# A change to a kernel

A Trainium2 kernel in raw Bass. Each change is traced through the code before it is run; then its result is given, and at the end why.

## The inputs

From the reference program:

~~~python
D_MODEL = 2048
BATCH = 1
SEQ = 512
DEPTH = 1
DEC_BATCH = 8
DEC_SEQ = 8
PAST_LEN = 2048
PAGE_SIZE = 128
ATT_HEADS = 16
ATT_HEAD_DIM = 64
D_ATT = ATT_HEADS * ATT_HEAD_DIM
Q_BLOCK = 128
D_SSM = D_MODEL
SSM_HEAD_DIM = 64
SSM_HEADS = D_SSM // SSM_HEAD_DIM
SSM_GROUPS = 8
SSM_STATE = 128
CONV_WIDTH = 4
CONV_DIM = D_SSM + 2 * SSM_GROUPS * SSM_STATE
SSD_CHUNK = 128
PEER_HEADS = 8
N_KEYS = 128
N_EXPERTS = N_KEYS * N_KEYS
PK_DIM = 256
PK_HALF = PK_DIM // 2
PK_TOPK = 16
PEER_BLOCK = 128
IN_SIZES = (D_ATT, D_ATT, D_ATT, ATT_HEADS, D_SSM, CONV_DIM, SSM_HEADS, D_MODEL, D_MODEL)
N_IN = 3 * D_ATT + ATT_HEADS + D_SSM + CONV_DIM + SSM_HEADS + 2 * D_MODEL
DEEPNORM_ALPHA = (2 * DEPTH) ** 0.25
DEEPNORM_BETA = (8 * DEPTH) ** -0.25
NORM_EPS = 1e-5
CACHE_FORGET_BIAS = 7.0
kernel_name = 'fox_mamba2_peer_hybrid_step'
~~~

The reference program's inputs, by name, type and shape:

~~~text
x_prompt: float32 [1, 512, 2048]
x_sample: float32 [8, 8, 2048]
cache_k: float32 [1, 160, 128, 16, 64]
cache_v: float32 [1, 160, 128, 16, 64]
cache_logf: float32 [1, 160, 128, 16]
state_ssm: float32 [1, 8, 32, 64, 128]
state_conv: float32 [1, 8, 3, 4096]
page_table: int32 [8, 16]
w_in: float32 [1, 2048, 13360]
b_fgate: float32 [1, 16]
conv_w: float32 [1, 4, 4096]
conv_b: float32 [1, 4096]
dt_bias: float32 [1, 32]
a_log: float32 [1, 32]
d_skip: float32 [1, 32]
ssm_norm_w: float32 [1, 2048]
w_br_att: float32 [1, 1024, 2048]
w_br_ssm: float32 [1, 2048, 2048]
w_out: float32 [1, 2048, 2048]
ln1_g: float32 [1, 2048]
ln1_b: float32 [1, 2048]
w_query: float32 [1, 2048, 2048]
sub_keys: float32 [1, 8, 2, 128, 128]
expert_u: float32 [1, 16384, 2048]
expert_v: float32 [1, 16384, 2048]
ln2_g: float32 [1, 2048]
ln2_b: float32 [1, 2048]
~~~

## The kernel

This version passes the check below. Parts that the changes do not touch are left out, as marked.

~~~python
from contextlib import ExitStack
import concourse.bass as bass
from concourse import mybir
F32 = mybir.dt.float32
F32R = mybir.dt.float32r
I32 = mybir.dt.int32
U32 = mybir.dt.uint32
ALU = mybir.AluOpType
ACT = mybir.ActivationFunctionType
AX = mybir.AxisListType.X
ds = bass.ds
P = 128
D = 2048
KT = D // P
TP, NB, TB = 512, 8, 8
TS = NB * TB
T = TP + TS
HALF = T // 2
AH, DH = 16, 64
DA = AH * DH
SH, SG, SR, SN = 32, 8, 4, 128
PAGES, PAGE = 16, 128
PH, NK, TOPK = 8, 128, 16
PICKS = PH * TOPK
ALPHA = 2.0 ** 0.25
# ... lines 26 to 32 stand in the diff
    def __init__(self, nc, ctx):
        self.nc, self.whole = nc, ctx
        self.ctx, self.sems = ExitStack(), []
    def pool_sem(self, name):
        return self.whole.enter_context(self.nc.semaphore(name))
    def sem(self, name):
        self.sems.append(self.ctx.enter_context(self.nc.semaphore(name)))
        return self.sems[-1]
    def run(self, stage, *args):
        self.last_ctx, self.last_sems = self.ctx, self.sems
        self.ctx, self.sems, self.held = ExitStack(), [], {}
        stage(self.nc, self, *args)
        self.last_ctx.close()
    def clear_last(self, pool):
        for s in self.last_sems:
            pool.sem_clear(s)
# ... lines 49 to 55 left out
    def hold(self, eng, name):
        if name not in self.held:
            self.held[name] = self.sem("held_" + name)
        eng.sem_inc(self.held[name], 1)
# ... lines 60 to 66 stand in the diff
    FIRST = 17
    SLOTS = 20
# ... lines 69 to 71 left out
    ROUNDS = (NT - FIRST) // SLOTS
# ... lines 73 to 78 stand in the diff
        xl = sb("a_xl", [P, KT, T], F32R)
        w = sb("a_w", [P, RING, KT * P])
# ... lines 81 to 88 left out
        w_in = [tl.sem(f"a_w_in{s}") for s in range(RING)]
        wh_out = tl.sem("a_wh_out")
        w_split = tl.sem("a_w_split")
        item_done = tl.sem("a_item_done")
        copied_a = tl.sem("a_copied_a")
        copied_v = tl.sem("a_copied_v")
        flight = tl.pool_sem("a_flight")
        stored = [tl.sem(f"a_stored{s}") for s in range(RING)]
# ... lines 97 to 99 left out
        spare = vout.rearrange("p b i n -> p (b i n)")
        m = sb("b_m", [64, T])
        e, u, l, c, cum, reset = [spare[0:64, i * T:(i + 1) * T] for i in range(6)]
        wf, ncum = e, u[0:AH, :]
        fac = spare[0:96, 6 * T:7 * T]
        facg = spare[:, 7 * T:7 * T + SG * 60].rearrange("p (g a q r) -> p g a q r", g=SG, a=5, q=3)
# ... lines 106 to 120 left out
        g_stored = tl.sem("b_stored")
# ... lines 122 to 127 left out
        sm = sb("d_sm", [P, 2, 4])
# ... lines 129 to 134 stand in the diff
        q_out = tl.sem("d_q_out")
# ... lines 136 to 147 left out
        stage = [flat(out[:, :, :]), flat(vout[:, 0, :, :]), flat(vout[:, 1, :, :]), flat(w[:, 2:4, :])]
        quarter = lambda x, q: x[:, 4 * q:4 * q + 4, :].rearrange("p k n -> p (k n)")
        def rounds(eng, body):
            for t in range(SLOTS):
                body(0, t)
            with eng.Fori(1, ROUNDS) as r:
                for t in range(SLOTS):
                    body(r, t)
        with nc.Block() as block:
            @block.sync
            def _(sp):
# ... lines 159 to 179 left out
                for k in range(2):
                    sp.dma_start(qa[DH + 1:DH + 2, k, :], io["ones_row"][:, 0:TP]).then_inc(d_const, 16)
# ... lines 182 to 195 stand in the diff
                    pe.wait_ge(w_split, it + 1)
                    if type(tau) is not int or tau >= 2:
                        pe.wait_ge(copied_a, tau - 1)
# ... lines 199 to 252 left out
                def body(r, t):
                    product(SLOTS * r + FIRST + t, SLOTS * r + FIRST + V_ITEMS + t, (FIRST + t) % 2, (FIRST + V_ITEMS + t) % 2)
                    s = step_of(t)
                    if s is not None:
                        scores(r, s)
                        if type(r) is not int or s >= 1:
                            turn(*back(r, s, 1))
                        if type(r) is not int or s >= 2:
                            values(*back(r, s, 2))
# ... lines 262 to 280 left out
            def _(act):
# ... lines 282 to 346 left out
                def copy_turned(r, s):
                    b = s % QB
                    n = (b + 1) * P
                    act.wait_ge(t_out, STEPS * r + s + 1)
# ... lines 351 to 356 stand in the diff
                    if s is not None and (type(r) is not int or r > 0 or s >= 1):
                        exps(*back(r, s, 1))
                    if not (last and t == SLOTS - 1):
                        split_late(*((r, t + 1) if t + 1 < SLOTS else (r + 1, 0)))
                    if s is not None and (type(r) is not int or r > 0 or s >= 2):
                        copy_turned(*back(r, s, 2))
                    if t % 5 == 3 and not (last and t == SLOTS - 2):
                        k = t // 5 + 1
# ... lines 365 to 370 stand in the diff
                    split_x(q)
# ... lines 372 to 399 left out
            def _(dve):
# ... lines 401 to 485 left out
                def output(h, k):
                    dve.wait_ge(pv_out, QB * h + QB)
# ... lines 488 to 493 stand in the diff
                    first = type(r) is int and r == 0
                    if s is not None and not (first and s == 0):
                        maximum(*back(r, s, 1))
                    if t % 5 == 0:
                        scale(4 * r + t // 5, t // 5, r)
                    if not (last and t == SLOTS - 1):
                        it = FIRST + V_ITEMS + t + 1
                        split(it, SLOTS * r + it + 1)
                    if s is not None and not (first and s == 0):
                        normalize(*back(r, s, 1))
# ... lines 504 to 509 stand in the diff
                split(1, 2)
                evict(0)
                dve.wait_ge(copied_a, 1)
# ... lines 513 to 520 left out
# ... lines 521 to 530 stand in the diff
                for t in range(SLOTS):
                    body(ROUNDS - 1, t, True)
# ... lines 533 to 536 left out
            def _(pool):
                def store(tau, r=0):
                    late = tau >= FIRST
                    pool.wait_ge(copied_a, SLOTS * r + tau + 1)
# ... lines 541 to 554 stand in the diff
                    tl.hold(pool, "a_pool")
# ... lines 556 to 565 stand in the diff
                        pool.wait_ge((v_copied_a, v_copied_v)[i % 2], (3, 2)[i % 2] * b + i // 2 + 1)
                        pool.dma_start(dr["v_tok"][t0 + skip:t0 + P, b * 512:b * 512 + 512], vout[skip:P, b, i, :]
# ... lines 568 to 583 stand in the diff
        pb = lambda n, s: ctx.enter_context(nc.psum_tensor(n, s, F32))
        ident = sb("c_ident", [P, P])
        mask_p = sb("c_mask_p", [P, P])
# ... lines 587 to 603 stand in the diff
        bmask = sb("c_bmask", [P, NB, P])
# ... lines 605 to 610 left out
        mo = sb("c_mo", [P, 2, T])
        ms = sb("c_ms", [P, T])
# ... lines 613 to 618 left out
# ... lines 619 to 632 stand in the diff
# ... lines 633 to 640 left out
        sel = sb("e_sel", [P, NB, HQ])
        maskn = sb("e_maskn", [P, TB])
# ... lines 643 to 653 stand in the diff
# ... lines 654 to 665 left out
# ... lines 666 to 685 stand in the diff
# ... lines 686 to 698 left out
        att_st = tl.sem("e_att_st")
# ... lines 700 to 713 stand in the diff
                        sp.dma_start(csb[:, g % 2, i, :], row.to_broadcast([P, T])).then_inc(loaded[g % 2], 16)
                def load_group(g):
                    k = g % 2
# ... lines 717 to 723 stand in the diff
                    sp.dma_start(kn[:, b % 2, :, :], dr["uT"][K0:K0 + 8, :, t0:t0 + TB].rearrange("a p n -> p a n")).then_inc(q_in[b % 2], 16)
                    sp.dma_start(ncn[:, b % 2, :], dr["ncum"][:, t0:t0 + TB]).then_inc(q_in[b % 2], 16)
# ... lines 726 to 732 stand in the diff
                sp.dma_start(tf[:, :, :], dr["facg"].rearrange("g p n -> p g n")).then_inc(const_in, 16)
# ... lines 734 to 739 left out
# ... lines 740 to 762 stand in the diff
# ... lines 763 to 765 left out
                    sp.dma_start(dr["attT"][:, :, TP + TB * g:TP + TB * g + TB].rearrange("a p n -> p a n"), oT[:, :, :]).then_inc(att_st, 16)
                    sp.wait_ge(group_done, g + 1)
# ... lines 768 to 781 stand in the diff
                        pool.wait_ge(k_used, n - RK + 1)
                    pool.indirect_dma_start(kr[:, n % RK, :], None, io["cache_k"],
                                            bass.IndirectOffsetOnAxis(ik[:, n:n + 1], axis=0)).then_inc(k_in[n % RK], 16)
                def page_v(b, c):
                    n = PAGES * b + c
                    if n >= RV:
# ... lines 788 to 800 stand in the diff
# ... lines 801 to 808 left out
# ... lines 809 to 838 stand in the diff
# ... lines 839 to 843 left out
                def before_matrix(g, c):
                    t0, n = CH[c]
# ... lines 846 to 867 left out
                def after_matrix(g, c):
                    t0, n = CH[c]
                    k, ck = g % 2, 5 * g + c
                    xc = xc2[:, k, :, :]
                    dve.wait_ge(y_out, ck + 1)
                    if c > 0:
                        v.tensor_tensor(t2[:, :, 0:n], p_o[:, :, 0:n], csj[:, k, :, t0:t0 + n], ALU.mult)
                        dve.drain()
# ... lines 876 to 882 stand in the diff
                            dve.wait_ge(h_st, 16 * (g - 1))
# ... lines 884 to 912 left out
                def normed(g):
                    dve.wait_ge(root_out, g + 1)
# ... lines 915 to 921 stand in the diff
                    if b:
                        dve.wait_ge(s_out, 4 * b)
# ... lines 924 to 934 stand in the diff
# ... lines 935 to 950 left out
                def outputs(b):
# ... lines 952 to 959 left out
# ... lines 960 to 983 stand in the diff
                    segments(g, 0)
# ... lines 985 to 992 stand in the diff
# ... lines 993 to 996 left out
# ... lines 997 to 1004 stand in the diff
# ... lines 1005 to 1011 left out
# ... lines 1012 to 1039 stand in the diff
                    k = g % 2
# ... lines 1041 to 1046 left out
                def decay(g, c):
# ... lines 1048 to 1054 stand in the diff
                        decay(g, c)
# ... lines 1056 to 1063 left out
                            decay(g, 4)
# ... lines 1065 to 1071 stand in the diff
                    if g < 7:
# ... lines 1073 to 1076 left out
            def _(pe):
                def tokens(g, c):
                    t0, n = CH[c]
# ... lines 1080 to 1086 stand in the diff
                    elif c:
# ... lines 1088 to 1092 left out
                def products(g, c):
# ... lines 1094 to 1099 left out
                    for j in range(2):
                        for i in range(2):
                            nc.tensor.matmul(p_y[:, j, 0:n], xpad[0:n, 2 * j + i, :], mm[0:n, 2 * j + i, 0:n],
# ... lines 1103 to 1108 stand in the diff
                                                        xc[:, 3, TP + TB * b:TP + TB * b + TB], start=True, stop=True)
# ... lines 1110 to 1135 left out
                def new_scores(b):
# ... lines 1137 to 1141 left out
                    nc.tensor.matmul(e_ps[:, 0, 0:TB], sel[0:AH, 0, :], ncn[:, b % 2, :], start=False, stop=True).then_inc(new_out, 1)
# ... lines 1143 to 1149 stand in the diff
                    for c in range(4 * u, 4 * u + 4):
# ... lines 1151 to 1223 left out
def front(nc, tl, io, dr):
# ... lines 1225 to 1227 left out
    RW = 3
# ... lines 1229 to 1233 left out
    with ExitStack() as ctx:
        place = lambda c, n, s, d=F32: c.enter_context(nc.sbuf_tensor(n, s, d))
        sb = lambda n, s: place(ctx, n, s)
# ... lines 1237 to 1257 left out
        gate, t2 = over(("f_gate", [P, 4, T]), ("f_t2", [P, T]))
# ... lines 1259 to 1268 left out
        const_in = tl.sem("f_const_in")
        gb_in = tl.sem("f_gb_in")
        w_in = [tl.sem(f"f_w_in{s}") for s in range(RW)]
        wh_out = tl.sem("f_wh_out")
        w_split = tl.sem("f_w_split")
# ... lines 1274 to 1401 left out
                def query(i):
                    m = i - Q1
                    g = m // NTL
                    lo, hi = COLS[g]
                    if m < 2:
                        pe.wait_ge(summed, (17, 20)[m])
                    if m >= 4:
                        pe.wait_ge(q_out, m - 3)
                    if m == 0:
                        pe.wait_ge(x1_split, 2)
                    if m == NTL:
                        pe.wait_ge(x1_split, 5)
                    for k in range(KT):
                        a, b = wh[:, i % 2, k * P:(k + 1) * P], wl[:, i % RW, k * P:(k + 1) * P]
                        xh, xl = x1h[g][:, k, :], x1l[:, k, lo:hi]
                        last = three(acc[:, m % 4, 0:hi - lo], ((a, xh), (a, xl), (b, xh)), k, 0, KT - 1)
                    last.then_inc(item_done, 1)
# ... lines 1419 to 1694 left out
def peer(nc, tl, io, dr):
    S = 2 * PH
# ... lines 1697 to 1707 left out
    with ExitStack() as ctx:
        sb = lambda n, s, d=F32: ctx.enter_context(nc.sbuf_tensor(n, s, d))
# ... lines 1710 to 1727 left out
        iota = sb("i_iota", [P, TOPK])
# ... lines 1729 to 1740 left out
        const_in = tl.sem("i_const_in")
# ... lines 1742 to 1771 left out
        slot = lambda j: place[j] % 2
        first_v = {0: P + HP, 4: 2 * P + HP, 1: 3 * P, 2: 4 * P, 3: 5 * P}
        h_flat = dr["Ha"].rearrange("a p n -> (a p n)").unsqueeze(1)
        with nc.Block() as block:
# ... lines 1776 to 1864 left out
                def gate(p):
                    j, n = ORDER[p], rows_of(ORDER[p])
                    act.wait_ge(best, p + 1)
                    nc.scalar.activation(gt[0:n, j, :], gt[0:n, j, :], ACT.Exp).then_inc(gate_e, 1)
# ... lines 1869 to 2126 left out
            def _(pool):
# ... lines 2128 to 2158 left out
                for p in range(2, 5):
                    j = ORDER[p]
                    for u in range(8):
                        nj, nu = (j, u + 1) if u < 7 else (j + 1, 0)
                        for k in range(UN):
                            if nj < 4:
                                pick(nj, UN * nu + k)
                            kk = UN * u + k
# ... lines 2167 to 2174 stand in the diff
    dr = dict(dr)
    dr["v_heads"] = dr["v_tok"].rearrange("t (h d) -> h t d", d=DH)
# ... lines 2177 to 2184 stand in the diff
    import numpy as np
# ... lines 2186 to 2194 left out
    w_in = a["w_in"][0]
    cut = np.cumsum([0, DA, DA, DA, AH, D, 4096, SH, D, D])
# ... lines 2197 to 2210 stand in the diff
    gate_par[32:64, 1] = a["a_log"][0]
# ... lines 2212 to 2215 left out
    cache_f = back(a["cache_logf"][0]).transpose(0, 2, 1).reshape(pool * AH, PAGE)
# ... lines 2217 to 2226 left out
    arrays = {
# ... lines 2228 to 2231 left out
# ... lines 2232 to 2238 stand in the diff
        "pages_by_head": np.repeat(a["page_table"][:, ::-1], AH, axis=0),
# ... lines 2240 to 2249 left out
    io = {n: nc.dram_tensor("in_" + n, w.shape, mb.dt.from_np(w.dtype), kind="ExternalInput").ap() for n, w in arrays.items()}
    dr = {n: nc.dram_tensor("out_" + n, s, F32, kind="ExternalOutput").ap() for n, s in OUTS.items()}
    dr.update({n: nc.dram_tensor("tmp_" + n, s, F32, kind="Internal").ap() for n, s in SCRATCH.items()})
# ... lines 2253 to 2255 left out
    kk = o["kT_out"].reshape(DA, T).T
# ... lines 2257 to 2264 stand in the diff
            c(ssm_p), c(conv[:3].reshape(1, 1, 3, 4096)),
            c(kk[TP:].reshape(1, NB, TB, AH, DH)), c(vv[TP:].reshape(1, NB, TB, AH, DH)), c(lf[TP:].reshape(1, NB, TB, AH)),
            c(ssm_s), c(conv[3:].reshape(1, NB, 3, 4096)))
~~~

## The check

Each version is built for the chip and then run in the instruction-level simulator with its race detector on. The run must end, and the outputs must be finite and agree with the reference within bounds. A version can fail by a data race, a semaphore race, a deadlock, NaN or inf, wrong values, a read of memory that it has not written, or a refusal by the build. The simulator fills memory that was never written with NaN and refuses most reads of bytes that still belong to an earlier tile. The race detector takes semaphore waits and drains, with what follows from them, as order. Queue order serves between TensorE's matmuls and transposes, except in the row-tile case below; on another engine it does not order a compute instruction's write after an earlier compute instruction's read, whatever the distance. It also counts as data races, when nothing orders them, two engines on one PSUM bank and 32-partition quadrant, reads included; two matmuls from different row tiles of one tiling mode into one bank and quadrant; and two Pool instructions in which different Q7 cores both read or both write the same 16 partitions, the cores being counted from each operand's start partition. A wait on an engine's compute instruction covers its earlier compute instructions. Most reads of SBUF or PSUM bytes last written under another tensor's name are refused, padding included.

## Change 1, to the kernel above

~~~diff
--- before.py
+++ after.py
@@ -26,7 +26,7 @@
 EPS = 1e-5
 NEG = -1e30
 LOW = -3.0e38
-MISC, Q0, K0, Z0, X0, B0, C0, GA0, GS0 = 0, 1, 9, 17, 33, 49, 57, 65, 81
+MISC, Q0, K0, X0, B0, C0, Z0, GA0, GS0 = 0, 1, 9, 17, 33, 41, 49, 65, 81
 NT = 97
 TT = [(i * P, min(P, T - i * P)) for i in range(5)]
 class Tools:
@@ -60,7 +60,7 @@
 def diagonal(ap, rows, width, blocks, start, size):
     v = ap.rearrange("p (j c) -> p j c", c=width + 2 * size)
     return v[rows[0]:rows[1], 0:blocks, start:start + size]
-def project_and_prompt(nc, tl, io, dr):
+def project_and_prompt(nc, tl, io, dr, rev, ik):
     RING = 4
     VB = KT // 4
     V_ITEMS = 2 * VB
@@ -73,6 +73,9 @@
     VT = [(t0 if n == P else T - P, P - n) for t0, n in TT]
     item_of = lambda tau: tau if tau == 0 else tau + V_ITEMS
     step_of = lambda t: None if t % 5 == 4 else 4 * (t // 5) + t % 5
+    CONV = [t for t in range(SLOTS) if t % 5 in (1, 3)]
+    PLAIN = [t for t in range(SLOTS) if t % 5 not in (1, 3)]
+    tile_of = lambda r, t: X0 + 8 * r + CONV.index(t) if t in CONV else Z0 + 12 * r + PLAIN.index(t)
     with ExitStack() as ctx:
         sb = lambda n, s, d=F32: ctx.enter_context(nc.sbuf_tensor(n, s, d))
         xh = sb("a_xh", [P, KT, T], F32R)
@@ -129,6 +132,28 @@
         o = sb("d_o", [DH, 2, TP])
         ident = sb("d_ident", [P, P])
         mask = sb("d_mask", [P, P])
+        with ExitStack() as below:
+            pg, lane, pf = [below.enter_context(nc.sbuf_tensor(*one)) for one in (
+                ("g_pg", [P, NB * PAGES], I32), ("g_lane", [P, NB * PAGES], I32), ("g_pf", [P, PAGES], I32))]
+        cv = sb("f_cv", [P, 2, T])
+        late = 7 * T + SG * 60
+        samp = spare[:, late:late + NB * (3 + TB)].rearrange("p (b t) -> p b t", t=3 + TB)
+        late = late + NB * (3 + TB)
+        tail = spare[:, late:late + 2 * (3 + 3 * NB)].rearrange("p (k n) -> p k n", k=2)
+        late = late + 2 * (3 + 3 * NB)
+        cp = spare[:, late:late + 4 * (5 + 3 * NB)].rearrange("p (k n) -> p k n", k=4)
+        cp_in = [tl.sem(f"f_cp_in{k}") for k in range(4)]
+        conv_sum = tl.sem("f_conv_sum")
+        conv_out = tl.sem("f_conv_out")
+        x_flight = tl.pool_sem("f_flight")
+        x_stored = tl.sem("f_stored")
+        il = sb("g_il", [P, PAGES], I32)
+        one = sb("g_one", [P, 1])
+        lf = spare[:, 0:PAGES * PAGE]
+        pg_in = tl.sem("g_pg_in")
+        lane_out = tl.sem("g_lane_out")
+        index_out = tl.sem("g_index_out")
+        lf_in = tl.pool_sem("g_lf_in")
         p_s, p_t, p_o = acc[:, 4:6, :], acc[:, 6, :], acc[:, 7, :]
         d_const = tl.sem("d_const_in")
         loaded = [tl.sem(f"d_loaded{k}") for k in range(2)]
@@ -182,14 +207,23 @@
                     sp.dma_start(ka[DH:DH + 1, k, :], io["ones_row"][:, 0:TP]).then_inc(d_const, 16)
                 for i in range(3, V_ITEMS):
                     load_v(i)
+                sp.dma_start(pg[:, :], io["pages"].rearrange("b c -> (b c)").unsqueeze(0).to_broadcast([P, NB * PAGES])
+                             ).then_inc(pg_in, 16)
+                sp.dma_start(pf[:, :], io["pages_by_head"]).then_inc(pg_in, 16)
                 for tau in range(1, FIRST):
                     load_tile(tau)
-                with sp.Fori(0, ROUNDS) as r:
-                    for t in range(SLOTS):
-                        it = FIRST + V_ITEMS + t
-                        sp.wait_ge(w_split, SLOTS * r + it - RING + 1)
-                        sp.dma_start(w[:, it % RING, :], io["w_in"][ds(SLOTS * r + FIRST + t, 1)].rearrange("a p k n -> (a p) (k n)")
-                                     ).then_inc(w_in[it % RING], 16)
+                def body(r, t):
+                    it = FIRST + V_ITEMS + t
+                    sp.wait_ge(w_split, SLOTS * r + it - RING + 1)
+                    sp.dma_start(w[:, it % RING, :], io["w_in"][ds(tile_of(r, t), 1)].rearrange("a p k n -> (a p) (k n)")
+                                 ).then_inc(w_in[it % RING], 16)
+                    if t in CONV:
+                        c = CONV.index(t)
+                        if type(r) is not int or c >= 4:
+                            sp.wait_ge(conv_sum, 8 * r + c - 3)
+                        sp.dma_start(cp[:, c % 4, :], io["conv_par"][ds(8 * r + c, 1)].rearrange("a p n -> (a p) n")
+                                     ).then_inc(cp_in[c % 4], 16)
+                rounds(sp, body)
             @block.tensor
             def _(pe):
                 def product(tau, it, slot, wslot):
@@ -351,6 +385,9 @@
                     if type(r) is not int or STEPS * r + s >= 2:
                         act.wait_ge(pv_out, STEPS * r + s - 1)
                     nc.scalar.copy(pT[:, s % 2, 0:b + 1, :], p_t[:, 0:n].rearrange("p (j q) -> p j q", q=P)).then_inc(tc_out, 1)
+                def silu(r, c):
+                    act.wait_ge(conv_sum, 8 * r + c + 1)
+                    nc.scalar.activation(cv[:, c % 2, :], cv[:, c % 2, :], ACT.Silu).then_inc(conv_out, 1)
                 back = lambda r, s, n: (r, s - n) if s >= n else (r - 1, s - n + STEPS)
                 def body(r, t, last=False):
                     s = step_of(t)
@@ -365,6 +402,8 @@
                         if type(r) is not int or 4 * r + k >= 2:
                             act.wait_ge(pv_out, STEPS * r + 4 * k - 4)
                         load_head(4 * r + k, k, r)
+                    if t - 1 in CONV:
+                        silu(r, CONV.index(t - 1))
                     evict_late(r, t)
                 split(0)
                 for q in range(4):
@@ -488,6 +527,31 @@
                     if type(h) is not int or h >= 2:
                         dve.wait_ge(o_stored, h - 1)
                     v.tensor_copy(o[:, k % 2, :], p_o[0:DH, :]).then_inc(o_out, 1)
+                def conv(r, t):
+                    c = CONV.index(t)
+                    slot = (FIRST + t) % RING
+                    raw, xc, par4 = out[:, slot, :], cv[:, c % 2, :], cp[:, c % 4, :]
+                    tap = lambda j: par4[:, j:j + 1]
+                    sv = xc[:, TP:T].rearrange("p (b t) -> p b t", t=TB)
+                    rv = raw[:, TP:T].rearrange("p (b t) -> p b t", t=TB)
+                    dve.drain()
+                    dve.wait_ge(copied_a, SLOTS * r + FIRST + t + 1)
+                    dve.wait_ge(cp_in[c % 4], 32 * r + 16 * (c // 4) + 16)
+                    if type(r) is not int or c >= 2:
+                        dve.wait_ge(x_stored, 8 * r + c - 1)
+                    v.tensor_copy(samp[:, :, 0:3], par4[:, 5:5 + 3 * NB].rearrange("p (b c) -> p b c", c=3))
+                    v.tensor_copy(samp[:, :, 3:3 + TB], rv)
+                    v.tensor_copy(tail[:, c % 2, 0:3], raw[:, TP - 3:TP])
+                    v.tensor_copy(tail[:, c % 2, 3:3 + 3 * NB].rearrange("p (b c) -> p b c", c=3), rv[:, :, TB - 3:TB])
+                    v.tensor_scalar(xc[:, 0:TP], raw[:, 0:TP], tap(3), par4[:, 4:5], ALU.mult, ALU.add)
+                    dve.drain()
+                    v.tensor_scalar(sv, samp[:, :, 3:3 + TB], tap(3), par4[:, 4:5], ALU.mult, ALU.add)
+                    for j in range(3):
+                        i = 3 - j
+                        dve.drain()
+                        v.scalar_tensor_tensor(xc[:, i:TP], raw[:, 0:TP - i], tap(j), xc[:, i:TP], ALU.mult, ALU.add)
+                        last = v.scalar_tensor_tensor(sv, samp[:, :, j:j + TB], tap(j), sv, ALU.mult, ALU.add)
+                    last.then_inc(conv_sum, 1)
                 back = lambda r, s, n: (r, s - n) if s >= n else (r - 1, s - n + STEPS)
                 def body(r, t, last=False):
                     s = step_of(t)
@@ -504,6 +568,25 @@
                     if t % 5 == 2 and not (first and t == 2):
                         output(4 * r + t // 5 - 1, t // 5 - 1)
                     evict(FIRST + t, r)
+                    if t in CONV:
+                        conv(r, t)
+                def page_indices():
+                    v.memset(one[:, :], 1.0)
+                    dve.wait_ge(lane_out, 1)
+                    dve.wait_ge(pg_in, 32)
+                    v.tensor_scalar(ik[:, :], pg[:, :], float(PAGE), None, ALU.mult)
+                    v.tensor_scalar(il[:, :], pf[:, :], float(AH), None, ALU.mult)
+                    dve.drain()
+                    v.tensor_scalar(pf[:, :], lane[:, 0:PAGES], AH - 1, None, ALU.bitwise_and)
+                    v.tensor_tensor(ik[:, :], ik[:, :], lane[:, :], ALU.add)
+                    dve.drain()
+                    v.tensor_tensor(il[:, :], il[:, :], pf[:, :], ALU.add)
+                    dve.drain().then_inc(index_out, 1)
+                def forget_sums():
+                    dve.wait_ge(lf_in, 16 * PAGES)
+                    v.tensor_tensor_scan(rev[:, :], one[:, :].to_broadcast([P, PAGES * PAGE]), lf, 0.0, ALU.mult, ALU.add)
+                    dve.drain()
+                    v.tensor_tensor(rev[:, :], rev[:, :], lf, ALU.subtract)
                 split(0, 1)
                 for q in range(4):
                     split_x(q)
@@ -521,10 +604,14 @@
                 for tau in range(1, FIRST):
                     split(item_of(tau) + 1, item_of(tau) + 2)
                     gates(tau)
+                    if tau == 12:
+                        page_indices()
                     evict(tau)
                 dve.wait_ge(d_const, 96)
                 for t in range(SLOTS):
                     body(0, t)
+                    if t == 14:
+                        forget_sums()
                 with dve.Fori(1, ROUNDS - 1) as r:
                     for t in range(SLOTS):
                         body(r, t)
@@ -541,14 +628,19 @@
                     pool.wait_ge(copied_v, SLOTS * r + tau + 1)
                     if tau == 0:
                         pool.wait_ge(m_out, 1)
+                    if late and tau - FIRST in CONV:
+                        pool.wait_ge(conv_sum, 8 * r + CONV.index(tau - FIRST) + 1)
+                        pool.sem_inc(stored[tau % RING], 16)
+                        return
                     if late:
                         tl.hold(pool, "a_pool")
-                        pool.dma_start(dr["uT"][ds(SLOTS * r + tau, 1)].rearrange("a p n -> (a p) n"), out[:, tau % RING, :]).then_inc(flight, 16)
+                        pool.dma_start(dr["uT"][ds(tile_of(r, tau - FIRST), 1)].rearrange("a p n -> (a p) n"), out[:, tau % RING, :]).then_inc(flight, 16)
+                        pool.wait_ge(flight, 16 * 12 * r + 16 * (FIRST + 8 + PLAIN.index(tau - FIRST) + 1))
                     else:
                         pool.dma_start(dr["uT"][tau], out[:, tau % RING, :]).then_inc(flight, 16)
                         if K0 <= tau < K0 + 8:
                             pool.dma_start(dr["kT_out"][tau - K0], out[:, tau % RING, :]).then_inc(flight, 16)
-                    pool.wait_ge(flight, 16 * SLOTS * r + 16 * (tau + 1) + 16 * min(max(tau - K0 + 1, 0), 8))
+                        pool.wait_ge(flight, 16 * (tau + 1) + 16 * min(max(tau - K0 + 1, 0), 8))
                     pool.sem_inc(stored[tau % RING], 16)
                 def store_head(h, k):
                     pool.wait_ge(o_out, h + 1)
@@ -556,10 +648,21 @@
                     pool.dma_start(dr["attT_heads"][ds(h, 1), :, 0:TP].rearrange("a p n -> (a p) n"), o[:, k % 2, :]).then_inc(o_flight, 16)
                     pool.wait_ge(o_flight, 16 * h + 16)
                     pool.sem_inc(o_stored, 1)
+                def store_conv(r, c):
+                    pool.wait_ge(conv_out, 8 * r + c + 1)
+                    tl.hold(pool, "a_pool")
+                    pool.dma_start(dr["xcT"][ds(8 * r + c, 1)].rearrange("a p n -> (a p) n"), cv[:, c % 2, :]).then_inc(x_flight, 16)
+                    tl.hold(pool, "a_pool")
+                    pool.dma_start(dr["convT"][ds(8 * r + c, 1)].rearrange("a p n -> (a p) n"), tail[:, c % 2, :]).then_inc(x_flight, 16)
+                    pool.wait_ge(x_flight, 32 * 8 * r + 32 * c + 32)
+                    pool.sem_inc(x_stored, 1)
                 def body(r, t):
+                    if t - 1 in CONV:
+                        store_conv(r, CONV.index(t - 1))
                     store(FIRST + t, r)
                     if t % 5 == 3 and not (type(r) is int and r == 0 and t == 3):
                         store_head(4 * r + t // 5 - 1, t // 5 - 1)
+                nc.gpsimd.iota(lane[:, :], pattern=[[0, NB * PAGES]], base=0, channel_multiplier=1).then_inc(lane_out, 1)
                 store(0)
                 for b in range(2):
                     for i, (t0, skip) in enumerate(VT):
@@ -568,16 +671,21 @@
                                        ).then_inc(v_stored, 16)
                 for tau in range(1, FIRST):
                     store(tau)
+                pool.wait_ge(index_out, 1)
+                pool.wait_ge(g_stored, 80)
+                for c in range(PAGES):
+                    pool.indirect_dma_start(lf[:, c * PAGE:(c + 1) * PAGE], None, io["cache_f"],
+                                            bass.IndirectOffsetOnAxis(il[:, c:c + 1], axis=0)).then_inc(lf_in, 16)
                 rounds(pool, body)
                 store_head(AH - 1, AH - 1)
                 pool.wait_ge(g_stored, 80)
-def mamba_and_samples(nc, tl, io, dr):
+def mamba_and_samples(nc, tl, io, dr, rev, ik):
     FACN = 5 * 3 * SR
-    GC = 24
-    RK, RV = 6, 4
+    GC = 4
+    RK, RV = 6, 8
     HQ = AH * TB
     QS, VS = HQ // 4, DA // 4
-    NLOAD = 16 * (1 + 4 + 1)
+    NLOAD = 16 * (1 + 4)
     CH = [(i * P, P) for i in range(4)] + [(TP, TS)]
     with ExitStack() as ctx:
         sb = lambda n, s, d=F32: ctx.enter_context(nc.sbuf_tensor(n, s, d))
@@ -587,17 +695,13 @@
         mask_s = sb("c_mask_s", [TS, TS])
         seqm = sb("c_seqm", [TS, NB])
         ones = sb("c_ones", [P, P])
-        raw = sb("c_raw", [P, 4, T])
-        old = sb("c_old", [P, 4, NB, 3])
         gc = sb("c_gc", [P, SG, GC])
         tf = sb("c_tf", [P, SG, FACN])
         z = sb("c_z", [P, 2, 2, T])
         csb = sb("c_csb", [P, 2, SR, T])
         csj = sb("c_csj", [P, 2, 2, T])
         h0 = sb("c_h0", [P, 2, NB, 2 * P])
-        samp = sb("c_samp", [P, 4, NB, 3 + TB])
         xc2 = sb("c_xc", [P, 2, 4, T])
-        tail = sb("c_tail", [P, 4, 3 + NB * 3])
         xpad = sb("c_xpad", [P, SR, P])
         xst = sb("c_xst", [P, 2 * P])
         btok = sb("c_btok", [P, P])
@@ -619,14 +723,6 @@
         kn = sb("e_kn", [P, 2, 8, TB])
         vn = sb("e_vn", [TB, DA])
         ncn = sb("e_ncn", [AH, 2, TB])
-        pg = sb("e_pg", [P, NB * PAGES], I32)
-        lane = sb("e_lane", [P, NB * PAGES], I32)
-        ik = sb("e_ik", [P, NB * PAGES], I32)
-        pf = sb("e_pf", [P, PAGES], I32)
-        il = sb("e_il", [P, PAGES], I32)
-        lf = sb("e_lf", [P, PAGES * PAGE])
-        rev = sb("e_rev", [P, PAGES * PAGE])
-        one = sb("e_one", [P, 1])
         qp = sb("e_qp", [P, 8 * (P + 2 * TB)])
         kr = sb("e_kr", [P, RK, DA])
         vr = sb("e_vr", [P, RV, DA])
@@ -643,11 +739,9 @@
         e_ps = pb("e_ps", [P, 4, 512])
         const_in = tl.sem("c_const_in")
         loaded = [tl.sem(f"c_loaded{k}") for k in range(2)]
+        h0_in = [tl.sem(f"c_h0_in{k}") for k in range(2)]
         gc_in = tl.sem("c_gc_in")
-        raw_in = tl.sem("c_raw_in")
-        padded = tl.sem("c_padded")
-        conv_sum = tl.sem("c_conv_sum")
-        conv_out = tl.sem("c_conv_out")
+        xc_in = [tl.sem(f"c_xc_in{k}") for k in range(2)]
         exp_out = tl.sem("c_exp_out")
         z_out = tl.sem("c_z_out")
         tok_out = tl.sem("c_tok_out")
@@ -666,20 +760,14 @@
         n_free = tl.sem("c_n_free")
         root_out = tl.sem("c_root_out")
         group_done = tl.sem("c_group_done")
-        tail_st = tl.sem("c_tail_st")
         m_st = tl.sem("c_m_st")
         h_st = tl.sem("c_h_st")
         s_st = tl.sem("c_s_st")
-        pg_in = tl.sem("e_pg_in")
-        lane_out = tl.sem("e_lane_out")
-        index_out = tl.sem("e_index_out")
         q_in = [tl.sem(f"e_q_in{k}") for k in range(2)]
         v_new_in = tl.sem("e_v_new_in")
-        lf_in = tl.sem("e_lf_in")
         k_in = [tl.sem(f"e_k_in{s}") for s in range(RK)]
         v_in = [tl.sem(f"e_v_in{s}") for s in range(RV)]
         q_out = tl.sem("e_q_out")
-        rev_out = tl.sem("e_rev_out")
         k_used = tl.sem("e_k_used")
         v_used = tl.sem("e_v_used")
         new_out = tl.sem("e_new_out")
@@ -700,14 +788,11 @@
         with nc.Block() as block:
             @block.sync
             def _(sp):
-                sp.dma_start(pg[:, :], io["pages"].rearrange("b c -> (b c)").unsqueeze(0).to_broadcast([P, NB * PAGES])
-                             ).then_inc(pg_in, 16)
-                sp.dma_start(pf[:, :], io["pages_by_head"]).then_inc(pg_in, 16)
-                def load_raw(g):
-                    sp.dma_start(raw[:, 0:2, :], dr["uT"][X0 + 2 * g:X0 + 2 * g + 2].rearrange("a p n -> p a n")).then_inc(raw_in, 16)
-                    for j, t0 in ((2, B0), (3, C0)):
-                        sp.dma_start(raw[:, j, :], dr["uT"][t0 + g]).then_inc(raw_in, 16)
-                    sp.dma_start(old[:, :, :, :].rearrange("p a b c -> p (a b c)"), io["conv_old"][g]).then_inc(raw_in, 16)
+                def load_xc(g):
+                    k = g % 2
+                    sp.dma_start(xc2[:, k, 0:2, :], dr["xcT"][2 * g:2 * g + 2].rearrange("a p n -> p a n")).then_inc(xc_in[k], 16)
+                    for j, t0 in ((2, B0 - X0), (3, C0 - X0)):
+                        sp.dma_start(xc2[:, k, j, :], dr["xcT"][t0 + g]).then_inc(xc_in[k], 16)
                 def load_sums(g):
                     for i in range(SR):
                         row = dr["cs"][SR * g + i:SR * g + i + 1, :]
@@ -717,7 +802,7 @@
                     sp.dma_start(z[:, k, :, :], dr["uT"][Z0 + 2 * g:Z0 + 2 * g + 2].rearrange("a p n -> p a n")).then_inc(loaded[k], 16)
                     if g >= 2:
                         sp.wait_ge(s_st, 16 * (g - 1))
-                    sp.dma_start(h0[:, k, :, :], io["ssm_old"][g]).then_inc(loaded[k], 16)
+                    sp.dma_start(h0[:, k, :, :], io["ssm_old"][g]).then_inc(h0_in[k], 16)
                 def load_new(b):
                     t0 = TP + TB * b
                     sp.dma_start(q[:, b % 2, :, :], dr["uT"][Q0:Q0 + 8, :, t0:t0 + TB].rearrange("a p n -> p a n")).then_inc(q_in[b % 2], 16)
@@ -726,7 +811,7 @@
                 def load_v(b):
                     t0 = TP + TB * b
                     sp.dma_start(vn[:, :], dr["v_tok"][t0:t0 + TB, :]).then_inc(v_new_in, 16)
-                load_raw(0)
+                load_xc(0)
                 sp.dma_start(gc[:, :, :], io["group_par"].rearrange("g p n -> p g n")).then_inc(gc_in, 16)
                 load_new(0)
                 sp.dma_start(ident[:, :], io["ident"]).then_inc(const_in, 16)
@@ -740,23 +825,16 @@
                 load_new(1)
                 load_sums(1)
                 load_group(1)
-                sp.wait_ge(padded, 1)
-                sp.dma_start(dr["convT"][0], tail[:, :, :].rearrange("p a n -> p (a n)")).then_inc(tail_st, 16)
-                sp.wait_ge(conv_sum, 4)
-                load_raw(1)
+                load_xc(1)
                 for g in range(8):
                     k = g % 2
-                    if g < 7:
-                        sp.wait_ge(padded, g + 2)
-                        sp.dma_start(dr["convT"][g + 1], tail[:, :, :].rearrange("p a n -> p (a n)")).then_inc(tail_st, 16)
                     sp.wait_ge(u_free, 4 * g + 4)
                     sp.dma_start(dr["ssm_pT"][g], hT[:, k, :]).then_inc(h_st, 16)
                     sp.dma_start(dr["ssm_sT"][g], h0[:, k, :, :]).then_inc(s_st, 16)
                     if g < 6:
                         load_sums(g + 2)
                     if g < 6:
-                        sp.wait_ge(conv_sum, 4 * g + 8)
-                        load_raw(g + 2)
+                        load_xc(g + 2)
                     sp.wait_ge(o_out, g + 1)
                     if g < 7:
                         load_v(g + 1)
@@ -768,14 +846,10 @@
                     sp.dma_start(dr["mT"][2 * g:2 * g + 2].rearrange("a p n -> p a n"), mo[:, :, :]).then_inc(m_st, 16)
                     if g < 6:
                         load_group(g + 2)
-                for s in (tail_st, h_st, s_st, m_st, att_st):
+                for s in (h_st, s_st, m_st, att_st):
                     sp.wait_ge(s, 128)
             @block.gpsimd
             def _(pool):
-                g = nc.gpsimd
-                g.iota(lane[:, :], pattern=[[0, NB * PAGES]], base=0, channel_multiplier=1).then_inc(lane_out, 1)
-                tl.clear_last(pool)
-                pool.wait_ge(index_out, 1)
                 def page_k(b, c):
                     n = PAGES * b + c
                     if n >= RK:
@@ -788,13 +862,9 @@
                         pool.wait_ge(v_used, n - RV + 1)
                     pool.indirect_dma_start(vr[:, n % RV, :], None, io["cache_v"],
                                             bass.IndirectOffsetOnAxis(ik[:, n:n + 1], axis=0)).then_inc(v_in[n % RV], 16)
-                def forgets(c):
-                    pool.indirect_dma_start(lf[:, c * PAGE:(c + 1) * PAGE], None, io["cache_f"],
-                                            bass.IndirectOffsetOnAxis(il[:, c:c + 1], axis=0)).then_inc(lf_in, 16)
-                for c in range(PAGES):
-                    forgets(c)
                 for c in range(RK):
                     page_k(0, c)
+                tl.clear_last(pool)
                 for b in range(NB):
                     more = b + 1 < NB
                     for c in range(RK, PAGES):
@@ -809,30 +879,6 @@
             @block.vector
             def _(dve):
                 v = nc.vector
-                def conv_edges(g):
-                    dve.wait_ge(raw_in, 64 * g + 64)
-                    if g:
-                        dve.wait_ge(tail_st, 16 * g)
-                    for a in range(4):
-                        v.tensor_copy(samp[:, a, :, 0:3], old[:, a, :, :])
-                        v.tensor_copy(samp[:, a, :, 3:3 + TB], raw[:, a, TP:T].rearrange("p (b t) -> p b t", t=TB))
-                        v.tensor_copy(tail[:, a, 0:3], raw[:, a, TP - 3:TP])
-                    dve.drain()
-                    for a in range(4):
-                        last = v.tensor_copy(tail[:, a, 3:3 + 3 * NB].rearrange("p (b c) -> p b c", c=3), samp[:, a, :, TB:TB + 3])
-                    last.then_inc(padded, 1)
-                def conv(g, a):
-                    xc = xc2[:, g % 2, :, :]
-                    tap = lambda j: gc[:, g, 4 * a + j:4 * a + j + 1]
-                    sv = xc[:, a, TP:T].rearrange("p (b t) -> p b t", t=TB)
-                    v.tensor_scalar(xc[:, a, 0:TP], raw[:, a, 0:TP], tap(3), gc[:, g, 16 + a:17 + a], ALU.mult, ALU.add)
-                    v.tensor_scalar(sv, samp[:, a, :, 3:3 + TB], tap(3), gc[:, g, 16 + a:17 + a], ALU.mult, ALU.add)
-                    for j in range(3):
-                        s = 3 - j
-                        dve.drain()
-                        v.scalar_tensor_tensor(xc[:, a, s:TP], raw[:, a, 0:TP - s], tap(j), xc[:, a, s:TP], ALU.mult, ALU.add)
-                        last = v.scalar_tensor_tensor(sv, samp[:, a, :, j:j + TB], tap(j), sv, ALU.mult, ALU.add)
-                    last.then_inc(conv_sum, 1)
                 def segments(g, c):
                     t0, n = CH[c]
                     k = g % 2
@@ -876,7 +922,7 @@
                         v.tensor_tensor(t2[:, :, 0:n], p_y[:, :, 0:n], t2[:, :, 0:n], ALU.add)
                         dve.drain()
                     for j in range(2):
-                        v.scalar_tensor_tensor(y[:, j, t0:t0 + n], xc[:, j, t0:t0 + n], gc[:, g, 20 + j:21 + j],
+                        v.scalar_tensor_tensor(y[:, j, t0:t0 + n], xc[:, j, t0:t0 + n], gc[:, g, j:j + 1],
                                                (p_y if c == 0 else t2)[:, j, 0:n], ALU.mult, ALU.add)
                     if c == 0:
                         if g >= 2:
@@ -915,7 +961,7 @@
                     v.reciprocal(ms[:, :], ms[:, :])
                     dve.drain()
                     for j in range(2):
-                        v.scalar_tensor_tensor(mo[:, j, :], z[:, g % 2, j, :], gc[:, g, 22 + j:23 + j], ms[:, :], ALU.mult, ALU.mult)
+                        v.scalar_tensor_tensor(mo[:, j, :], z[:, g % 2, j, :], gc[:, g, 2 + j:3 + j], ms[:, :], ALU.mult, ALU.mult)
                     dve.drain().then_inc(group_done, 1)
                 def query(b):
                     dve.wait_ge(q_in[b % 2], 48 * (b // 2) + 48)
@@ -924,11 +970,6 @@
                     v.tensor_scalar(diagonal(qp, (0, DH), P, 8, 0, TB), q[0:DH, b % 2, :, :], DH ** -0.5, None, ALU.mult)
                     v.tensor_scalar(diagonal(qp, (DH, P), P, 8, TB, TB), q[DH:P, b % 2, :, :], DH ** -0.5, None, ALU.mult)
                     dve.drain().then_inc(q_out, 1)
-                def forget_sums():
-                    dve.wait_ge(lf_in, 16 * PAGES)
-                    v.tensor_tensor_scan(rev[:, :], one[:, :].to_broadcast([P, PAGES * PAGE]), lf[:, :], 0.0, ALU.mult, ALU.add)
-                    dve.drain()
-                    v.tensor_tensor(rev[:, :], rev[:, :], lf[:, :], ALU.subtract).then_inc(rev_out, 1)
                 def new_scores(b):
                     dve.wait_ge(new_out, b + 1)
                     v.tensor_tensor(sn[:, :], e_ps[:, 0, 0:TB], maskn[:, :], ALU.add)
@@ -960,24 +1001,9 @@
                     dve.drain().then_inc(d_out, 1)
                 v.memset(xpad[:, :, :], 0.0)
                 v.memset(qp[:, :], 0.0)
-                v.memset(one[:, :], 1.0)
-                dve.wait_ge(lane_out, 1)
-                dve.wait_ge(pg_in, 32)
-                v.tensor_scalar(ik[:, :], pg[:, :], float(PAGE), None, ALU.mult)
-                v.tensor_scalar(il[:, :], pf[:, :], float(AH), None, ALU.mult)
-                dve.drain()
-                v.tensor_scalar(pf[:, :], lane[:, 0:PAGES], AH - 1, None, ALU.bitwise_and)
-                v.tensor_tensor(ik[:, :], ik[:, :], lane[:, :], ALU.add)
-                dve.drain()
-                v.tensor_tensor(il[:, :], il[:, :], pf[:, :], ALU.add)
-                dve.drain().then_inc(index_out, 1)
-                conv_edges(0)
+                query(0)
+                dve.wait_ge(const_in, 128)
                 dve.wait_ge(gc_in, 16)
-                for a in range(4):
-                    conv(0, a)
-                query(0)
-                forget_sums()
-                dve.wait_ge(const_in, 128)
                 for g in range(8):
                     new_scores(g)
                     dve.wait_ge(exp_out, g + 1)
@@ -985,8 +1011,6 @@
                     before_matrix(g, 0)
                     matrix(g, 0)
                     segments(g, 1)
-                    if g < 7:
-                        conv_edges(g + 1)
                     after_matrix(g, 0)
                     before_matrix(g, 1)
                     matrix(g, 1)
@@ -997,8 +1021,6 @@
                     before_matrix(g, 2)
                     matrix(g, 2)
                     segments(g, 3)
-                    if g < 7:
-                        conv(g + 1, 2)
                     after_matrix(g, 2)
                     before_matrix(g, 3)
                     matrix(g, 3)
@@ -1012,28 +1034,18 @@
                     if g < 7:
                         query(g + 1)
                     after_matrix(g, 4)
-                    if g < 7:
-                        conv(g + 1, 3)
                     for u in range(2):
                         sample_states(g, u)
-                    if g < 7:
-                        conv(g + 1, 0)
                     for u in range(2, 4):
                         sample_states(g, u)
                     gated(g)
-                    if g < 7:
-                        conv(g + 1, 1)
                     mean_square(g)
                     outputs(g)
                 normed(7)
             @block.scalar
             def _(act):
-                def conv(g):
+                def gate(g):
                     k = g % 2
-                    xc = xc2[:, k, :, :]
-                    for i, a in enumerate((2, 3, 0, 1) if g else range(4)):
-                        act.wait_ge(conv_sum, 4 * g + i + 1)
-                        nc.scalar.activation(xc[:, a, :], xc[:, a, :], ACT.Silu).then_inc(conv_out, 1)
                     act.wait_ge(loaded[k], NLOAD * (g // 2) + NLOAD)
                     nc.scalar.activation(z[:, k, :, :], z[:, k, :, :], ACT.Silu).then_inc(z_out, 1)
                 def decays(g):
@@ -1048,7 +1060,7 @@
                     t0, n = CH[c]
                     act.wait_ge(seg_out, 5 * g + c + 1)
                     nc.scalar.activation(seg[0:n, :, 0:n], seg[0:n, :, 0:n], ACT.Exp).then_inc(decay_out, 1)
-                conv(0)
+                gate(0)
                 decays(0)
                 for g in range(8):
                     for c in range(4):
@@ -1065,7 +1077,7 @@
                     act.wait_ge(tn_out, g + 1)
                     nc.scalar.copy(pnT[:, :], e_ps[0:TB, 3, 0:P]).then_inc(tnc_out, 1)
                     if g < 7:
-                        conv(g + 1)
+                        gate(g + 1)
                     act.wait_ge(l_out, g + 1)
                     act.wait_ge(o_out, g + 1)
                     nc.scalar.mul(ov[:, :], e_ps[:, 0, 0:VS], st[:, 11:12]).then_inc(oc_out, 1)
@@ -1080,7 +1092,7 @@
                     k, ck = g % 2, 5 * g + c
                     xc = xc2[:, k, :, :]
                     if c == 0:
-                        pe.wait_ge(conv_out, 4 * g + 4)
+                        pe.wait_ge(xc_in[g % 2], 48 * (g // 2) + 48)
                         if g:
                             pe.wait_ge(u_free, 4 * g)
                             pe.wait_ge(n_free, g)
@@ -1103,6 +1115,7 @@
                                              start=(i == 0), stop=(i == 1))
                     pe.wait_ge(b_out, ck + 1)
                     if c == 4:
+                        pe.wait_ge(h0_in[k], 16 * (g // 2) + 16)
                         for j in range(2):
                             for b in range(NB):
                                 last = nc.tensor.matmul(p_o[:, j, TB * b:TB * b + TB], h0[:, k, b, j * P:(j + 1) * P],
@@ -1143,7 +1156,6 @@
                 def scores(b, u):
                     if u == 0:
                         pe.wait_ge(sn_out, b + 1)
-                        pe.wait_ge(rev_out, 1)
                     if u == 2 and b:
                         pe.wait_ge(d_out, b)
                     bank = e_ps[:, u, :]
@@ -2167,8 +2179,8 @@
                             if not (j == 1 and kk < R):
                                 gather(first_v[j] + kk, io["expert_v"], ei[:, j, kk:kk + 1])
 OUTS = {"y": (T, D), "kT_out": (8, P, T), "v_tok": (T, DA), "logfT": (AH, T), "ssm_pT": (SG, P, 2 * P),
-        "ssm_sT": (SG, P, NB, 2 * P), "convT": (SG, P, 4 * 27)}
-SCRATCH = {"uT": (NT, P, T), "cum": (AH, T), "ncum": (AH, T), "cs": (SH, T), "facg": (SG, P, 60), "mT": (KT, P, T),
+        "ssm_sT": (SG, P, NB, 2 * P), "convT": (32, P, 27)}
+SCRATCH = {"uT": (NT, P, T), "xcT": (32, P, T), "cum": (AH, T), "ncum": (AH, T), "cs": (SH, T), "facg": (SG, P, 60), "mT": (KT, P, T),
            "attT": (8, P, T), "mixT": (KT, P, T), "x1": (T, D), "x1T": (KT, P, T), "qT": (KT, P, T),
            "Ha": (P, P, 3 * P)}
 def build(nc, io, dr):
@@ -2177,8 +2189,13 @@
     dr["attT_heads"] = dr["attT"].rearrange("a (h p) n -> (a h) p n", p=DH)
     whole = ExitStack()
     tl = Tools(nc, whole)
-    for stage in (project_and_prompt, mamba_and_samples, front, peer):
-        tl.run(stage, io, dr)
+    with ExitStack() as both:
+        rev = both.enter_context(nc.sbuf_tensor("e_rev", [P, PAGES * PAGE], F32))
+        ik = both.enter_context(nc.sbuf_tensor("e_ik", [P, NB * PAGES], I32))
+        tl.run(project_and_prompt, io, dr, rev, ik)
+        tl.run(mamba_and_samples, io, dr, rev, ik)
+    tl.run(front, io, dr)
+    tl.run(peer, io, dr)
     tl.close()
     whole.close()
 def kernel(**inputs):
@@ -2197,14 +2214,11 @@
     q, k, v, fg, z, xbc, dt, ga, gs = (w_in[:, cut[i]:cut[i + 1]] for i in range(9))
     zeros = lambda *s: np.zeros(s, f32)
     misc = np.concatenate([fg, zeros(D, 16), dt, zeros(D, 64)], axis=1)
-    w_all = np.concatenate([misc, q, k, z, xbc, ga, gs], axis=1)
-    def group4(w):
-        t = w.reshape((32, P) + w.shape[1:])
-        pick = np.array([[2 * g, 2 * g + 1, 16 + g, 24 + g] for g in range(SG)])
-        return np.moveaxis(t[pick], 2, 1)
+    w_all = np.concatenate([misc, q, k, xbc, z, ga, gs], axis=1)
     pairs = lambda w: w.reshape(SG, 2, P).transpose(0, 2, 1)
-    group_par = np.concatenate([group4(a["conv_w"][0].T).reshape(SG, P, 16), group4(a["conv_b"][0]).reshape(SG, P, 4),
-                                pairs(np.repeat(a["d_skip"][0], 64)), pairs(a["ssm_norm_w"][0])], axis=2)
+    conv_par = np.concatenate([a["conv_w"][0].T, a["conv_b"][0][:, None], a["state_conv"][0].transpose(2, 0, 1).reshape(4096, 3 * NB)],
+                              axis=1).reshape(32, P, 5 + 3 * NB)
+    group_par = np.concatenate([pairs(np.repeat(a["d_skip"][0], 64)), pairs(a["ssm_norm_w"][0])], axis=2)
     gate_par = zeros(64, 2)
     gate_par[0:AH, 0] = a["b_fgate"][0]
     gate_par[32:64, 0] = a["dt_bias"][0]
@@ -2232,7 +2246,7 @@
         "seqm": (np.arange(TS)[:, None] // TB == np.arange(NB)[None, :]).astype(f32),
         "sel_hq": (np.arange(P)[:, None, None] == AH * np.arange(NB)[None, :, None] + np.arange(P)[None, None, :] // TB).astype(f32),
         "iota16": np.broadcast_to(np.arange(TOPK, dtype=f32), (P, TOPK)),
-        "conv_old": group4(a["state_conv"][0].transpose(2, 0, 1)).reshape(SG, P, 4 * NB * 3),
+        "conv_par": conv_par,
         "group_par": group_par,
         "ssm_old": a["state_ssm"][0].reshape(NB, SG, 2 * P, SN).transpose(1, 3, 0, 2),
         "cache_k": cache_k, "cache_v": cache_v, "cache_f": cache_f, "pages": a["page_table"][:, ::-1],
@@ -2257,8 +2271,7 @@
     vv, lf = o["v_tok"], o["logfT"].T
     ssm_p = o["ssm_pT"].transpose(0, 2, 1).reshape(1, 1, SH, 64, SN)
     ssm_s = o["ssm_sT"].transpose(2, 0, 3, 1).reshape(1, NB, SH, 64, SN)
-    order = np.argsort(np.array([[2 * g, 2 * g + 1, 16 + g, 24 + g] for g in range(SG)]).ravel())
-    conv = o["convT"].reshape(SG, P, 4, 27).transpose(0, 2, 1, 3).reshape(32, P, 27)[order].reshape(4096, 27).T
+    conv = o["convT"].reshape(4096, 27).T
     c = np.ascontiguousarray
     return (c(o["y"][:TP].reshape(1, TP, D)), c(o["y"][TP:].reshape(NB, TB, D)),
             c(kk[:TP].reshape(1, 1, TP, AH, DH)), c(vv[:TP].reshape(1, 1, TP, AH, DH)), c(lf[:TP].reshape(1, 1, TP, AH)),
~~~

### Trace

1. Hunks in order.
   - Constants: X0=17, B0=33, C0=41, Z0=49. Stage one now takes `rev, ik`.
   - CONV steps are t = 1,3,6,8,11,13,16,18, with `tile_of` mapping steps to tiles.
   - New SBUF: `pg`, `lane`, `pf` (freed by `below`), `cv`, `il`, `one`. Views of `vout`: `samp`, `tail`, `cp`, `lf`. New semaphores for these.
   - SP: loads of `pg`, `pf`, `cp`. ACT: `silu`. DVE: `conv`, `page_indices`, `forget_sums`. Pool: iota, gathers into `lf`, `store_conv`, and conv tiles no longer stored raw.
   - Stage two: `raw`, `old`, `samp`, `tail` and the index code go. RV becomes 8, GC 4, NLOAD 80; `h0_in` and `xc_in` are new; `load_xc` loads the finished xc; `clear_last` moves.
   - DVE prologue of stage two: only two memsets, `query(0)` and two waits remain.
   - Host arrays: `conv_par`, `group_par`, `convT` (32,P,27).

2. Tile numbering. Conv tiles are 17+8r+i, so 17..48. Plain ones are 49+12r+i, so 49..96. The weights are concatenated `misc, q, k, xbc, z, ga, gs`, which matches. `tail` holds 3+24 columns and `conv_par` holds 4+1+24, the columns that `tap`, `par4[:, 4:5]` and `par4[:, 5:5 + 3 * NB]` read. `gc` columns 0..3 match `group_par`. Numbers agree.

3. Views in `spare`. It has 2·5·512 = 5120 columns. `samp` starts at 4032+480 = 4512, `tail` at 4600, `cp` at 4654, ending at 4770, so it fits. Does `lf` (0..2048) overwrite live gate data? Pool first runs `pool.wait_ge(g_stored, 80)`, five DMAs, which matches the gate outputs logfT, cum, ncum, cs and facg. The gate code and its wait on the v stores are left out, so nothing stronger is claimed. SP's first `cp` load is behind `w_split` ≥ 23, DVE's split at tau=13.

4. `cv` reuses the bytes of `pg`, `lane`, `pf`. Their last readers are DVE's in `page_indices` at tau=12, which ends in `dve.drain().then_inc(index_out, 1)`. `cv` is first written at step t=1 of round 0, and both halves (prompt and `sv`) are written before ACT reads them. No stale read.

5. Counts in the conv pipeline. `cp_in[c % 4]` gets two loads a round: the wait is 32r+16(c//4)+16, so c=0, r=0 gives 16 and c=4, r=3 gives 128. The reload at r=1, c=0 waits `conv_sum` ≥ 5, that is conv 4 of round 0, the last user of slot 0. `flight` before the rounds is 17+8 = 25 stores; then 12 a round, as the new formula says. These hold.

6. `if type(r) is not int or c >= 2: dve.wait_ge(x_stored, 8 * r + c - 1)` is suspicious: DVE's last round uses the integer r=3, so c=0 and c=1 skip the wait while round 2's `cv` stores may run. At r=3, t=1 the tile is tau=78, slot 2; reuse of that `out` slot needs the store of tau=74, round 2, t=17. In Pool's body 17, `store_conv` of c=6 waits `x_flight` before `store(FIRST + 17)` raises `stored`. For t=3 the slot needs body 19, which first stores c=7. The body of `evict` is left out, but DVE cannot refill `out` safely without that wait. The skipped wait is thereby covered.

7. Cycle check. ACT at t runs `silu` for t-1, which needs DVE's conv(t-1), which needs ACT's evict at t-1: already issued. Pool at t waits `conv_out` from ACT's body t, ahead of that body's evict. ACT's evict at t needs Pool's body t-4. `forget_sums` after t=14 needs gathers that Pool issues before body 0. No cycle among printed lines.

8. Within `conv`: the opening `dve.drain()` orders `samp` overwrites after earlier reads and this tile's DVE evict; `copied_a` covers ACT's half. A drain stands between the `samp` copies and their use, and before every tap. `tail` and `xc` overwrites lie behind the `cv` store completion of step 6. Ordered.

9. Stage two loads. `xc_in` counts three DMAs, 48 per use; PE waits at c=0. SP refills `xc2[:, k]` for g+2 after `u_free` ≥ 4g+4, which follows `after_matrix(g, 4)` on DVE and PE's matmuls on that slot. `h0_in` is awaited by PE at c=4; DVE's `sample_states` comes after `y_out` of that chunk, so it inherits the wait. NLOAD = 16·5 matches z plus four csb rows. RV=8 adds 16384 bytes while 21428 leave, so that stage shrinks. Stage one grows by 13380 (`rev`, `ik`, `cv`, `il`, `one`), but its total cannot be formed from the printed lines.

10. Removed prologue on DVE. Before, after `v.memset(qp[:, :], 0.0)` came the index code with three drains, `conv_edges(0)` and `conv(0, a)` with more, and only then `query(0)`. Now the lines are `v.memset(xpad...)`, `v.memset(qp[:, :], 0.0)`, `query(0)`. What orders the memset before the diagonal writes in `query`?
    - `query(0)` runs `dve.wait_ge(q_in[b % 2], 48)`: a wait for SP's DMAs, which says nothing of the memset.
    - `if b:` skips the `s_out` wait at b=0.
    - Next is `v.tensor_scalar(diagonal(qp, (0, DH), P, 8, 0, TB), ...)`, writing columns 144j..144j+7 on partitions 0..63, then the twin on partitions 64..127 at 144j+8..144j+15.
    - The drain in `query` comes after both writes.

11. Overlap: `qp` has 8·(128+16) = 1152 columns, all written by the memset, and the diagonal writes land inside them. Two DVE writes to the same bytes have neither a drain nor a semaphore on the first between them. Could queue order close it? The check takes semaphore waits and drains as order and grants queue order only to TensorE. The Trainium skill's VectorE page says the pipeline DRAIN is a start-to-start gap and not a data-visibility fence. Nothing printed closes it.

12. The companion memset of `xpad` is safe: its next writes follow the `dve.drain().then_inc(q_out, 1)` at the end of `query(0)`. The moved `clear_last` names only the previous stage's semaphores, and that stage has its own Block. `rev` and `ik` are likewise written in the earlier Block, `rev`'s last write being followed by many DVE drains.

13. Weighing. Step 10 does not depend on timing: the pair is unordered in program text, so a detector working from waits and drains meets it whenever stage two starts. Steps 3 and 9 leave only unseen lines. The remaining doubt is whether a same-engine write after write is reported. The forecast is a data race on `qp` between the memset and the first `query`.

Verdict before the run: it fails with a data race (chance of passing: 24 in 100).

### Result

The version failed with a data race.

~~~text
RaceCondition: Single-core race (core 0)
WRITE(e_qp) without proper synchronization with prior op WRITE(e_qp) which is DVE instruction #982, but this WRITE is only synchronized with DVE instructions through #980.
Prior Instruction I-11947 : DVE Memset out=[dt.float32@e_qp_set:[[1152, 128], [1, 1152]]] mode=Const constant=0 
Current Instruction I-11949 : DVE TensorScalarPtr wait:S[e_q_in0]>=48 out=[dt.float32@e_qp_set:[[1152, 64], [144, 8], [1, 8]]] in=[dt.float32@e_q_set:[[128, 64], [1, 64]], 0.125] op0=AluOpType.mult reverse0=False op1=AluOpType.bypass reverse1=False apply_transpose=False is_tensor_scalar_addr=False is_scalar_tensor_tensor=False is_tensor_tensor_scan=False negate_second_output=False 
~~~

## Trying a fix

Steps 10 and 11 found this fault. I-11947, DVE #982, is `v.memset(qp[:, :], 0.0)` over 1152 columns; I-11949 is `query(0)`'s first diagonal write, 8 blocks at stride 144, synchronized with DVE only through #980. Its `e_q_in0` wait orders SP's loads, not the memset.

~~~diff
--- before.py
+++ after.py
@@ -1002,4 +1002,5 @@
                 v.memset(xpad[:, :, :], 0.0)
                 v.memset(qp[:, :], 0.0)
+                dve.drain()
                 query(0)
                 dve.wait_ge(const_in, 128)
~~~

The drain stands between the memset and both diagonal writes of `query(0)`, so both halves of `qp` are covered, and `xpad` as well. It adds no semaphore count, no space and no wait on another engine. Later queries are unchanged. The remaining risk is a fault in stage two that this race hid, for instance in the `h0_in` or `xc_in` hand-over or the deeper `vr` ring; their printed counts agree, so a pass is likely. Chance of passing: 87 in 100.

The patched version passed the check.

The run confirms that the drain orders the memset before the first writes of `query(0)` and that no further fault which the check reports stood behind the race; the patched version was not run on a chip. The patch cures the fault and keeps the change whole. No other printed place needs the same drain.

## Why change 1 failed

The deciding rule comes from the check: on DVE, queue order alone does not order overlapping writes; a drain between them does, and so does a wait on the earlier write or on a later compute instruction of that engine.

In the kernel before the change, the index code stood between the memset and `query(0)`. Its `dve.drain()` calls, with those of `conv_edges(0)` and `conv(0, a)`, supplied the order. The change moved that code to stage one.

Whether a chip would be harmed is unclear: the Trainium skill's VectorE page measures same-engine reads of fresh writes as stale, which is a different pair of accesses. A late zero would erase scaled queries.

The trace in hindsight. The forecast was right. Step 10 decided it: it listed what lies between the memset and the first diagonal write and found no order for this pair, which the message names. The recount agrees: 8·144 = 1152 columns, `spare` views ending at 4770, 21428 bytes leaving stage two, 13380 added to stage one, and tau=78 in slot 2 behind tau=74.

Steps 3, 6, 7 and 9 leaned on left-out lines: the gate code, `evict`, and where `w_split` and `u_free` are raised. The patched version keeps all that code and passes, so in the simulator the doubts on the `lf` overlay, the skipped `x_stored` wait and cycles close, and stage one's space closes at the build. Step 13's doubt, whether a same-engine write over a write is reported, is settled by the message.

To carry over. When a block is moved out from between a DVE memset and a partial overwrite of the same buffer, check whether the block's drains were the only order between the two writes; a wait on a DMA semaphore that says nothing of the memset does not replace them.
